# A change to a kernel

A Trainium2 kernel in raw Bass. Each change is traced through the code before it is run; then its result is given, and at the end why.

## The inputs

From the reference program:

~~~python
D_MODEL = 1024
BATCH = 1
SEQ = 256
DEPTH = 1
NSA_HEADS = 8
NSA_KV_GROUPS = 2
NSA_HPG = NSA_HEADS // NSA_KV_GROUPS
NSA_HEAD_DIM = 64
CMP_BLOCK = 32
CMP_STRIDE = 16
CMP_HIDDEN = 256
SLC_BLOCK = 64
SLC_COUNT = 16
WINDOW = 512
Q_BLOCK = 128
ROPE_THETA = 500000.0
ROPE_DIM = NSA_HEAD_DIM // 4
RET_HEADS = 4
RET_HEAD_DIM = 128
RET_CHUNK = 128
RET_ROT_BASE = 10000.0
MLP_HIDDEN = 4 * D_MODEL
NORM_EPS = 1e-6
NEG = -1e30
BIG = 1e30
NSA_Q_W = NSA_HEADS * NSA_HEAD_DIM
NSA_KV_W = NSA_KV_GROUPS * NSA_HEAD_DIM
RET_W = RET_HEADS * RET_HEAD_DIM
IN_SIZES = (NSA_Q_W, NSA_KV_W, NSA_KV_W, NSA_KV_W, NSA_KV_W, NSA_KV_W, NSA_KV_W, 3 * NSA_HEADS,
            RET_W, RET_W, RET_W, RET_W, D_MODEL, D_MODEL)
IN_WIDTH = sum(IN_SIZES)
MEM_LEN = 256
EPS = 1e-6
CHUNK = 64
SSD_D_INNER = D_MODEL
SSD_HEAD_DIM = 64
SSD_HEADS = SSD_D_INNER // SSD_HEAD_DIM
SSD_GROUPS = 2
SSD_STATE = 128
SSD_CONV = 4
SSD_CONV_CH = SSD_D_INNER + 2 * SSD_GROUPS * SSD_STATE
DT_MIN = 1e-3
def setup_inputs(seed=0):
    out = dict(first_inputs(seed))
    for name, value in second_inputs(seed + 1).items():
        if name != "x":
            out[name + "_2"] = value
    return out
def setup_inputs(seed=0):
    import zlib
    import numpy as np
    out = dict(_drawn_inputs(seed))
    spreads = {}
    factors = {'norm_mix': 2.808,
     'cmp_pos_k': 8.0,
     'cmp_pos_v': 2.811,
     'norm_mix_2': 2.838,
     'ssd_conv_b_2': 4.543,
     'ssd_norm_2': 5.445,
     'gla_b_a_2': 8.0,
     'gla_norm_2': 8.0,
     'norm_xattn_2': 8.0,
     'norm_mem_2': 8.0,
     'norm_ffn_2': 12.1,
     'norm_final_2': 8.011,
     'ssd_D_2': 8.0}
    for name, (base, spread) in spreads.items():
        noise = np.random.default_rng([zlib.crc32(name.encode()), seed]).standard_normal(out[name].shape)
        drawn = base * np.exp(spread * noise) if base else spread * noise
        out[name] = __import__('jax').numpy.asarray(drawn.astype(out[name].dtype))
    for name, factor in factors.items():
        out[name] = (out[name] * factor).astype(out[name].dtype)
    return out
~~~

## The kernel

This version passes the check below. Parts that the changes do not touch are left out, as marked.

~~~python
import math
from collections import deque, namedtuple
from contextlib import ExitStack
import numpy as np
import concourse.bass as bass
import concourse.mybir as mybir
F32 = mybir.dt.float32
F32R = mybir.dt.float32r
I32 = mybir.dt.int32
ALU = mybir.AluOpType
ACT = mybir.ActivationFunctionType
AX = mybir.AxisListType
P = 128
# ... lines 14 to 19 left out
ROOM = 28102
NEVER = 1 << 30
CONSTS = dict(upper=128, after=128, causal=128, cmask=30, crow=2, decay=1024, inv=72, keep=256, strips=30, own=8)
COLS = dict(norm_mix=8, norm_mlp=8, norm_mix_2=8, ssd_norm_2=8, gla_norm_2=2, norm_xattn_2=8, norm_mem_2=8,
            norm_ffn_2=8, conv_w=48, conv_b=12, gla_b=4, pe_k=16, pe_v=16)
ROWS = dict(norm_final=1024, norm_final_2=1024, ssd_dt_bias_2=16, ssd_A_log_2=16, ssd_D_2=16)
MIX, MLP, MIX2, MEM, XATTN, FFN = range(6)
SEMS = (
    "x0", "x1", "ident", "consts", "cols", "rows", "pos", "w1k", "w1v", "w2k", "w2v", "wa2", "mem", "out",
    "pe", "hi", "lo",
    "act_step", "dve_step", "pool_step",
# ... lines 31 to 37 stand in the diff
)
Group = namedtuple("Group", "bank at use")
class Tile:
    def __init__(self, i, srcs, k, n, raw, h, l, load):
        self.i, self.srcs, self.k, self.n = i, srcs, k, n
        self.raw, self.h, self.l = raw, h, l
        self.slot, self.load = i % RAW, load
        self.release = None
def offsets(sizes):
    at, out = 0, {}
# ... lines 48 to 51 left out
def bc(v, axis, shape):
    return v.unsqueeze(axis).to_broadcast(shape)
def halves(v):
    return v.rearrange("p (s n) -> p s n", s=2)
def chunks(v, n):
    return v.rearrange("p (c n) -> p c n", c=n)
class Room:
    def __init__(self, tensor, at):
        self.tensor, self.at = tensor, at
# ... lines 61 to 64 left out
def build(nc, a, out):
    with ExitStack() as ctx:
# ... lines 67 to 73 left out
        ident_, junk, half, ssq = sbuf("ident", [P, P]), sbuf("junk", [P, D]), sbuf("half", [P, 16]), sbuf("ssq", [P, 256])
        rows_rstd = sbuf("rows_rstd", [P, 256])
        final_col = sbuf("final_col", [P, 16])
        ident = ident_[:, :]
        with nc.sbuf_tensor("room", [P, ROOM], F32) as room:
            pass
        room_r = sbuf("room_r", [P, ROOM], F32R)
        psum = ctx.enter_context(nc.psum_tensor("ps", [P, 8, 512], F32))
        s = {n: ctx.enter_context(nc.semaphore("s_" + n)) for n in SEMS}
        landed = [ctx.enter_context(nc.semaphore(f"s_landed{i}")) for i in range(RAW)]
        taken = [ctx.enter_context(nc.semaphore(f"s_taken{b}")) for b in range(8)]
# ... lines 85 to 89 left out
        upper, after = const("upper"), const("after")
        def f32(at, n):
            return room[:, at:at + n]
        def pair(at, c):
            return [room_r[:, at + i * 256 * c:at + (i + 1) * 256 * c].rearrange("p (c n) -> p c n", c=c)
# ... lines 95 to 119 left out
        half_of = lambda g: slice(64 * g, 64 * g + 64)
# ... lines 121 to 152 left out
        decay = chunks(const("decay"), 4)
        rss, rrs = stat(8), stat(8)
        ups = [pair(4096 + 1024 * i, 2) for i in range(4)]
        tmps = [chunks(f32(8192 + 512 * i, 512), 2) for i in range(4)]
        r2 = Room(room, 8192)
        craw = chunks(r2.take(3108), 12)
# ... lines 159 to 168 stand in the diff
        gq = chunks(r2.take(1024), 4)
        gk_all = r2.take(1024)
        gk = chunks(gk_all, 4)
        gv = r2.take(2048).rearrange("p (t n) -> p t n", t=2)
        a1T = r2.take(256)
        xs_all = r2.take(2048)
        at_sig = r2.at - 1024
        xs = xs_all.rearrange("p (t n) -> p t n", t=2)
        X = r2.take(2048).rearrange("p (t n) -> p t n", t=2)
        Xd = r2.take(1024)
# ... lines 179 to 185 stand in the diff
        oT = pair(8192, 8)
        gr = f32(12288, 2048).rearrange("p (t n) -> p t n", t=2)
        la, bcum = (chunks(zs_all[:, i:i + 1024], 4) for i in (0, 1024))
        kt_ = la
        kh = chunks(xs_all[:, 0:1024], 4)
        sig2 = chunks(f32(at_sig, 4096), 16)
        ST = [chunks(v, 4) for v in (gk_all[:, 0:512], gk_all[:, 512:1024], CB_all[:, 0:512])]
        ke, qe = (chunks(r2.take(512), 4) for _ in range(2))
        dec = r2.take(16)
        dec3 = dec.rearrange("p (h c) -> p h c", c=4)
# ... lines 196 to 210 left out
        where = {}
# ... lines 212 to 214 left out
        def tensor(e):
            count, uses, fifo, seen = 0, [0] * 8, deque(range(8)), {}
            def need(sem, n):
                if seen.get(id(sem), 0) < n:
                    seen[id(sem)] = n
                    e.wait_ge(sem, n)
            def out_of(*names):
                for name in names:
                    need(taken[where[name].bank], where[name].use)
            def bank():
                b = fifo.popleft()
                uses[b] += 1
                if uses[b] > 1:
                    need(taken[b], uses[b] - 1)
                return b
# ... lines 230 to 237 left out
            def done(inst):
                nonlocal count
                count += 1
                inst.then_inc(s["pe"], 1)
                return count
            def ends(inst, name, b):
                where[name] = Group(b, done(inst), uses[b])
                fifo.append(b)
# ... lines 246 to 258 left out
            def group(ps, pairs):
                for i, (l, r) in enumerate(pairs):
                    last = e.matmul(ps, l, r, start=i == 0, stop=i == len(pairs) - 1)
                return last
            def fm(name, w, c0, cn, hT, ready, first=0, paired=False):
                K = w.shape[0] // P
                for q0 in range(256 * first, cn, 256):
# ... lines 266 to 282 left out
                    ends(last, (name, q0 // 256), b)
# ... lines 284 to 329 left out
            def step(n=1):
                for _ in range(n):
                    next(fill, None)
# ... lines 333 to 453 left out
            C = psum[:, b, 0:240].rearrange("p (t i n) -> p t i n", t=2, i=4)
# ... lines 455 to 521 left out
            for p in range(8):
# ... lines 523 to 540 left out
                if p % 4 == 3:
                    ends(last, ("O", t), ob)
# ... lines 543 to 551 left out
            def mlp(u, n, up, w_down):
                own = [bank() for _ in range(4)]
                def down(q, h):
# ... lines 555 to 557 left out
                    for t in range(2):
                        ps, tok = psum[:, own[2 * h + t], :], slice(t * P, t * P + P)
# ... lines 560 to 564 left out
                        if q == n - 1:
                            ends(last, (("down", u), h, t), own[2 * h + t])
# ... lines 567 to 594 left out
            def conv():
# ... lines 596 to 602 left out
            conv()
# ... lines 604 to 608 left out
            for t in range(2):
                last = e.transpose(psum[:, b, 16 * t:16 * t + 16], a1T[32:48, t * P:t * P + P], ident[32:48, 32:48])
            ends(last, "dt", b)
            conv()
            step(2)
            conv()
            step(2)
            conv()
            step(2)
            for t in range(2):
                for q in range(2):
                    need(s["silu"], 2 * q + 2)
                    turn(("xs", t, q), [cv[:, 4 * q + j, t * P:t * P + P] for j in range(4)])
# ... lines 622 to 629 stand in the diff
                b = bank()
# ... lines 631 to 640 stand in the diff
                nonlocal yb
                t, q = quads[i]
                g = q // 2
                if q % 2 == 0:
                    yb = bank()
                need(s["E"], i + 1)
                need(s["X"], t + 1)
                for h in range(4):
                    o = 256 * (q % 2) + 64 * h
                    last = group(psum[:, yb, o:o + 64], [(E[i % 3][:, h, :], X[:, t, 256 * q + 64 * h:256 * q + 64 * h + 64])])
# ... lines 651 to 653 left out
                ends(last, ("y", t, g), yb)
                where["diag", i] = where["y", t, g]
                if t:
                    b = bank()
                    need(s["Xd"], 1)
                    out_of(("CB", g))
                    ends(group(psum[:, b, :], [(CB[:, g, P:256], Xd[:, 512 * g:512 * g + 512])]), ("yx", g), b)
# ... lines 661 to 669 stand in the diff
                step()
                diag(i)
                if i < 6:
                    step()
                if i in (2, 4, 6):
                    y_out(*((0, 0), (0, 1), (1, 0))[i // 2 - 1])
# ... lines 676 to 679 left out
            for i in range(2):
                b = bank()
                for c in range(2):
                    h = 2 * i + c
                    last = group(psum[:, b, 256 * c:256 * c + 256], [(wa2[:, h * P:h * P + P], a1T[0:16, :])])
                ends(last, ("la", i), b)
# ... lines 686 to 689 left out
            for t in range(2):
                b = bank()
                c0, c1 = 2 * t * 64, 2 * t * 64 + 64
                for h in range(4):
                    o = psum[:, b, h * P:h * P + P]
                    group(o[0:64, 0:64], [(kt_[:, h, c0:c1], gq[:, h, c0:c1])])
                    group(o[0:64, 64:P], [(kh[:, h, c0:c1], gq[:, h, c1:c1 + 64])])
                    last = group(o[64:P, :], [(kt_[:, h, c1:c1 + 64], gq[:, h, c0:c1 + 64])])
                ends(last, ("ST", t), b)
# ... lines 699 to 701 left out
            for h in range(4):
                last = group(psum[:, b, h * P:h * P + P], [(ke[:, h, :], qe[:, h, :])])
            ends(last, "ST2", b)
# ... lines 705 to 710 left out
            for j in range(4):
                t, i = divmod(j, 2)
                b = bank()
                for c in range(2):
# ... lines 715 to 718 left out
                    last = group(psum[:, b, 256 * c:256 * c + 256], pairs)
                ends(last, ("o", j), b)
# ... lines 721 to 739 left out
            for h in range(4):
                b = bank()
                out_of(("qx", h), ("mk", h))
                for t in range(2):
                    last = group(psum[:, b, 256 * t:256 * t + 256],
                                 [(qx[:, 2 * h + c, t * P:t * P + P], mkT[:, 2 * h + c, :]) for c in range(2)])
                ends(last, ("xS", h), b)
# ... lines 747 to 755 left out
            for h in range(4):
# ... lines 757 to 760 left out
                for c in range(2):
                    f = 256 * h + 128 * c
                    last = group(psum[:, b, 256 * c:256 * c + 256], [(mv[:, i, f:f + P], pxT[:, h, i, :]) for i in range(2)])
                ends(last, ("ox", h), b)
# ... lines 765 to 776 left out
        def scalar(e):
            hi, steps, behind, behind_at = 0, 0, iter(()), NEVER
            def step(inst):
                nonlocal steps
                steps += 1
                inst.then_inc(s["act_step"], 1)
            def settle():
                e.wait_ge(s["act_step"], steps)
            def round_tile():
# ... lines 786 to 790 left out
                e.activation(t.h, t.raw, ACT.Copy).then_inc(s["hi"], 1)
                hi += 1
            def until(v):
                nonlocal behind_at
                while True:
                    tile_at = gives_back(hi) if hi < len(tiles) else NEVER
                    if min(tile_at, behind_at) >= v:
                        return
                    if behind_at <= tile_at:
                        behind_at = next(behind, NEVER)
                    else:
                        round_tile()
# ... lines 803 to 807 left out
            def full(name):
                until(where[name].at)
                e.wait_ge(s["pe"], where[name].at)
            def emptied(inst, name):
                inst.then_inc(taken[where[name].bank], 1)
            def out_of(name):
                e.wait_ge(taken[where[name].bank], where[name].use)
# ... lines 815 to 818 left out
            def sum_of(v, t, q, u):
# ... lines 820 to 824 left out
                e.activation(junk[:, h:h + 512], v[:, t, 512 * q:512 * q + 512], ACT.Square, accum_out=sums[sq_of[u]][t][q],
                             scale=1 / 32).then_inc(s["sumsq"], 1)
            def rounds(u, q, eager=False):
                for t in range(2):
# ... lines 829 to 832 left out
                    e.activation(dst_of[u][0][:, 4 * q:4 * q + 4, t * P:t * P + P],
                                 chunks(big[:, t, 512 * q:512 * q + 512], 4), ACT.Copy).then_inc(s["xT_hi"], 1)
            def mixed(u, sig):
                for q in range(4):
                    full((("second", u), q))
                    e.wait_ge(s["mix"], 4 * u + q + 1)
                    e.activation(mixT[u][0][:, 2 * q:2 * q + 2, :], sig[:, 8 + 2 * q:10 + 2 * q, :], ACT.Copy).then_inc(s["mix_hi"], 1)
# ... lines 840 to 894 left out
            def tm_out(dst, name, blocks, u, f=ACT.Copy):
                for blk in range(blocks):
                    for t in range(2):
# ... lines 898 to 900 left out
                        e.activation(dst[:, t, 512 * blk:512 * blk + 512], psum[:, g.bank, :], f,
                                     scale=scaled(u, t)).then_inc(taken[g.bank], 1)
# ... lines 903 to 926 left out
            for c in range(2):
                inst = e.activation(hid[1][:, c, :].rearrange("p (g i n) -> p g i n", g=2, i=4),
# ... lines 929 to 935 left out
            for g in range(2):
                r, c = half_of(g), slice(15 * g, 15 * g + 15)
                inst = e.activation(kTc[r, c], psum[r, where["kTc"].bank, c], ACT.Copy)
# ... lines 939 to 944 left out
            e.activation(pc2, pc2, ACT.Exp).then_inc(s["pc_exp"], 1)
            def scores(p):
# ... lines 947 to 952 left out
                for g in range(2):
                    S = halves(psum[:, where["S", p, g].bank, 0:2 * nk])
                    for br in range(2):
                        n = 2 * g + br
                        inst = e.activation(probs_of(p)[:, g, br, :], S[:, br, :], ACT.Exp, bias=nmax[:, p, n:n + 1],
                                            scale=0.125, accum_out=psums[:, p, n:n + 1])
                        if br == 0:
                            step(inst)
                        else:
                            emptied(inst, ("S", p, g))
# ... lines 963 to 973 left out
            for p in range(8):
# ... lines 975 to 985 left out
                if p in (5, 7):
                    t = (p - 5) // 2
                    full(("retT", t))
                    e.activation(retT[0][:, :, t * P:t * P + P], chunks(psum[:, where["retT", t].bank, :], 4),
                                 ACT.Copy).then_inc(s["retT_hi"], 1)
                if p % 4 == 3:
                    t = p // 4
                    full(("O", t))
                    e.activation(nsaT[0][:, :, t * P:t * P + P], chunks(psum[:, where["O", t].bank, :], 4),
                                 ACT.Copy).then_inc(s["oT_hi"], 1)
                if p < 7:
                    probs_T(p + 1)
            until(where["sig", 7].at + 1)
# ... lines 999 to 1001 left out
            def up(q):
                full(("up", q))
                r = tmps[q % 4]
                e.activation(r, halves(psum[:, where["up", q].bank, :]), ACT.Relu).then_inc(s["up"], 1)
                if q >= 4:
                    until(where["down", 0, q - 4].at)
                    e.wait_ge(s["pe"], where["down", 0, q - 4].at)
                out_of(("up", q))
                e.activation(ups[q % 4][0], r, ACT.Copy).then_inc(s["up_hi"], 1)
# ... lines 1011 to 1013 left out
            for q in range(2):
                for t in range(2):
                    e.wait_ge(s["z"], 2 * q + t + 1)
                    c = slice(512 * q, 512 * q + 512)
                    e.activation(big[:, t, c], z[:, t, c], ACT.Square, accum_out=zsums[t][q], scale=1 / 32).then_inc(s["zsq"], 1)
            def silu(q):
                e.wait_ge(s["conv"], 2 * q + 2)
                v = cv[:, 2 * q:2 * q + 2, :]
                e.activation(v, v, ACT.Silu).then_inc(s["silu"], 1)
            def conv_in(q):
                full(("cv", q))
                out_of(("cv", q))
                for i in (2 * q, 2 * q + 1):
                    e.activation(cv[:, i, :], craw[:, i, 0:256], ACT.Identity, scale=cw[:, i, 0:1],
                                 bias=col("conv_b")[:, i:i + 1]).then_inc(s["conv_in"], 1)
# ... lines 1029 to 1032 left out
            until(where["spread", MIX2].at)
            put_behind(projections2())
            e.wait_ge(s["pad"], 1)
            conv_in(0)
            conv_in(1)
            until(where["cv", 2].at + 2)
            for t in range(2):
                e.wait_ge(s["zrstd"], t + 1)
                e.activation(x[:, t, :], z[:, t, :], ACT.Copy, scale=rstd[sq_of[MIX2]][t]).then_inc(s["y"], 1)
            conv_in(2)
            e.wait_ge(s["rows"], 80)
            e.activation(Aexp, row("ssd_A_log_2"), ACT.Exp).then_inc(s["Aexp"], 1)
            full("dt")
            e.wait_ge(s["soft_e"], 1)
            e.activation(e_, e_, ACT.Exp).then_inc(s["soft_exp"], 1)
            conv_in(3)
            silu(0)
            silu(1)
            conv_in(4)
            silu(2)
            conv_in(5)
            for q in range(3, 6):
                silu(q)
# ... lines 1056 to 1070 stand in the diff
                e.activation(yT[0][:, 4 * g:4 * g + 4, t * P:t * P + P], chunks(xs[:, t, 512 * g:512 * g + 512], 4),
                             ACT.Copy).then_inc(s["yT_hi"], 1)
            seg(0)
            seg(1)
            for i in range(8):
                if i + 2 < 8:
                    seg(i + 2)
# ... lines 1078 to 1089 left out
            until(where["la", 1].at + 2)
            e.wait_ge(s["la_min"], 1)
            step(e.activation(tmpg, tmpg, ACT.Exp))
            settle()
            e.activation(tmpg, tmpg, ACT.Ln, bias=1.0).then_inc(s["la_ln"], 1)
            until(where["la", 1].at + 4)
            e.wait_ge(s["bcum"], 4)
            e.activation(tmpg, bcum, ACT.Exp, scale=1 / 16).then_inc(s["bexp"], 1)
            e.activation(kt_, bcum, ACT.Exp, scale=-1 / 16).then_inc(s["bexp"], 1)
            until(where["la", 1].at + 5)
            e.wait_ge(s["klast"], 1)
            e.activation(kh, kh, ACT.Exp, scale=1 / 16).then_inc(s["khexp"], 1)
            e.activation(dec.unsqueeze(2), bcum.rearrange("p h (c n) -> p (h c) n", c=4)[:, :, 63:64], ACT.Exp,
                         scale=1 / 16).then_inc(s["dec"], 1)
            until(max(where["r", 1, 1].at + 1, where["la", 1].at + 6))
# ... lines 1105 to 1110 left out
            def o_T(j):
# ... lines 1112 to 1114 left out
                e.activation(oT[0][:, c0:c0 + 4, t * P:t * P + P], chunks(gr[:, t, 512 * (j % 2):512 * (j % 2) + 512], 4),
                             ACT.Copy).then_inc(s["oT2_hi"], 1)
# ... lines 1117 to 1126 left out
            until(where["sig2", 7].at + 3)
# ... lines 1128 to 1135 left out
            for h in range(4):
                full(("xS", h))
                e.wait_ge(s["px_max"], h + 1)
                for t in range(2):
                    inst = e.activation(px[:, t, h, :], psum[:, where["xS", h].bank, 256 * t:256 * t + 256], ACT.Exp,
                                        bias=xm[:, 2 * h + t:2 * h + t + 1], scale=x_scale[:, t:t + 1],
                                        accum_out=xden[:, 2 * h + t:2 * h + t + 1])
                    if t == 0:
                        step(inst)
                    else:
                        emptied(inst, ("xS", h))
# ... lines 1147 to 1150 left out
            for h in range(4):
# ... lines 1152 to 1154 left out
                e.activation(oxT[0][:, 2 * h:2 * h + 2, :], halves(psum[:, where["ox", h].bank, :]),
                             ACT.Copy).then_inc(s["ox_hi"], 1)
            residual("xo", FFN)
            until(where["spread", FFN].at)
            for q in range(11):
                full(("gate", q))
                out_of(("gate", q))
                e.activation(tmps[q % 4], tmps[q % 4], ACT.Silu).then_inc(s["gated"], 1)
# ... lines 1163 to 1166 left out
                e.activation(ups[q % 4][0], tmps[q % 4], ACT.Copy).then_inc(s["up_hi"], 1)
# ... lines 1168 to 1170 left out
        def vector(e):
            lo, steps, behind, behind_at = 0, 0, iter(()), NEVER
            def step(inst):
                nonlocal steps
                steps += 1
                inst.then_inc(s["dve_step"], 1)
            def settle():
                e.wait_ge(s["dve_step"], steps)
            def rest_of_tile():
# ... lines 1180 to 1182 left out
                e.tensor_tensor(t.l, t.raw, t.h.bitcast(F32), ALU.subtract).then_inc(s["lo"], 1)
                lo += 1
            def until(v):
                nonlocal behind_at
                while True:
                    tile_at = gives_back(lo) if lo < len(tiles) else NEVER
                    if min(tile_at, behind_at) >= v:
                        return
                    if behind_at <= tile_at:
                        behind_at = next(behind, NEVER)
                    else:
                        rest_of_tile()
# ... lines 1195 to 1199 left out
            def full(name):
                until(where[name].at)
                e.wait_ge(s["pe"], where[name].at)
            def emptied(inst, name):
                inst.then_inc(taken[where[name].bank], 1)
            def out_of(name):
                e.wait_ge(taken[where[name].bank], where[name].use)
            def bank_of(name):
                return psum[:, where[name].bank, :]
            def tt(o, i0, i1, op):
                return e.tensor_tensor(o, i0, i1, op)
            def ts(o, i, s1, op0, s2=None, op1=None):
                return e.tensor_scalar(o, i, s1, s2, op0) if op1 is None else e.tensor_scalar(o, i, s1, s2, op0, op1)
            def stt(o, i, sc, i1, op0, op1):
                return e.scalar_tensor_tensor(out=o, in0=i, scalar=sc, in1=i1, op0=op0, op1=op1)
            def rest(src, dst, hi_sem, n, done_sem):
                e.wait_ge(s[hi_sem], n)
                tt(dst[1], src, dst[0].bitcast(F32), ALU.subtract).then_inc(s[done_sem], 1)
# ... lines 1218 to 1232 left out
            def residual(name, u, factor=None, factor_in=None, n=0):
                for q in range(2):
                    for t in range(2):
# ... lines 1236 to 1238 left out
                        if factor is None:
                            inst = tt(x[:, t, c], bank_of((name, q, t)), x[:, t, c], ALU.add)
                        else:
                            e.wait_ge(s[factor_in], n + t + 1)
                            inst = stt(x[:, t, c], bank_of((name, q, t)), factor[:, t:t + 1], x[:, t, c], ALU.mult, ALU.add)
# ... lines 1244 to 1266 left out
            def gated(u, sig):
# ... lines 1268 to 1274 left out
            def mixed(u, sig):
                until(where[("first", u), 3].at + 1)
                for q in range(4):
# ... lines 1278 to 1282 left out
                    tt(g, g, f, ALU.add).then_inc(s["mix"], 1)
# ... lines 1284 to 1323 left out
            def rotate(o1, o2, i1, i2, c, sn, shape, sem):
# ... lines 1325 to 1335 left out
                tt(o1, v[0], v[1], ALU.subtract).then_inc(s[sem], 1)
                tt(o2, v[2], v[3], ALU.add).then_inc(s[sem], 1)
# ... lines 1338 to 1361 left out
            for i, pe_col in enumerate(("pe_k", "pe_v")):
# ... lines 1363 to 1366 left out
                tt(win_b[i][:, 0:480].rearrange("p (j g c) -> p j g c", j=16, g=2), src,
                   col(pe_col).unsqueeze(2).unsqueeze(3).to_broadcast([P, 16, 2, 15]), ALU.add).then_inc(s["windows"], 1)
# ... lines 1369 to 1377 left out
            C = bank_of("cmp")[:, 0:240].rearrange("p (t i g c) -> p t g i c", t=2, i=4, g=2)
            for t in range(2):
                for g in range(2):
                    inst = stt(pc[:, t, 4 * g:4 * g + 4, :], C[:, t, g, :, :], 0.125,
# ... lines 1382 to 1390 left out
            tt(pc2, pc2, bc(mxc, 2, [P, 16, 15]), ALU.subtract).then_inc(s["pc_sub"], 1)
# ... lines 1392 to 1399 left out
            tt(pc2, pc2, cf.to_broadcast([P, 16, 15]), ALU.mult).then_inc(s["pc"], 1)
# ... lines 1401 to 1403 left out
            def scores(p):
# ... lines 1405 to 1407 left out
                S = both(p, nk)
# ... lines 1409 to 1412 left out
                step(e.tensor_reduce(mx.rearrange("p (g b) -> p g b", g=2), S, AX.X, ALU.max))
                settle()
                ts(mx, mx, -0.125, ALU.mult).then_inc(s["nmax"], 1)
            def weigh(p):
# ... lines 1417 to 1426 left out
                tt(v, v, bc(sm, 2, [P, 4, P * (t + 1)]), ALU.mult).then_inc(s["weighed"], 1)
# ... lines 1428 to 1430 left out
            for p in range(8):
                if p in (5, 7):
# ... lines 1433 to 1436 left out
                    tt(ro, ro, bc(rrs[:, 4 * t:4 * t + 4], 2, [P, 4, P]), ALU.mult).then_inc(s["ret"], 2)
# ... lines 1438 to 1441 left out
                if p in (2, 3):
                    for h in (2 * p - 4, 2 * p - 3):
                        full(("RS", h))
                        step(tt(RS[:, h, 0:256], bank_of(("RS", h))[:, 0:256], decay[:, h, :], ALU.mult))
                        emptied(tt(RS[:, h, 256:384], bank_of(("RS", h))[:, 256:384], decay[:, h, 0:P], ALU.mult), ("RS", h))
                if p in (4, 6):
# ... lines 1448 to 1452 left out
                    emptied(tt(ro, chunks(bank_of(("RO", t)), 4), ro, ALU.mult), ("RO", t))
                if p in (5, 7):
                    t = (p - 5) // 2
                    until(where["retT", t].at)
                    e.wait_ge(s["retT_hi"], t + 1)
                    h_, l_ = place(retT, 0, t)
                    emptied(tt(l_, chunks(bank_of(("retT", t)), 4), h_.bitcast(F32), ALU.subtract), ("retT", t))
                if p % 4 == 3:
                    t = p // 4
                    until(where["O", t].at)
                    e.wait_ge(s["oT_hi"], t + 1)
                    h_, l_ = place(nsaT, 0, t)
                    emptied(tt(l_, chunks(bank_of(("O", t)), 4), h_.bitcast(F32), ALU.subtract), ("O", t))
            mixed(0, sig1)
            residual("wo", MLP)
            for q in range(16):
# ... lines 1469 to 1471 left out
                emptied(stt(r, halves(bank_of(name)), 0.0, r, ALU.max, ALU.mult), name)
# ... lines 1473 to 1478 left out
            def conv_in(q):
                until(where["cv", q].at)
                next(into_craw, None)
            def conv(q):
                c = 2 * q
                e.wait_ge(s["conv_in"], c + 2)
                at = {}
                for j in range(1, 4):
                    for i in (c, c + 1):
                        if j > 1:
                            e.wait_ge(s["dve_step"], at[i])
                        inst = stt(cv[:, i, :], craw[:, i, j:j + 256], cw[:, i, j:j + 1], cv[:, i, :], ALU.mult, ALU.add)
                        if j < 3:
                            step(inst)
                            at[i] = steps
                        else:
                            inst.then_inc(s["conv"], 1)
            conv_in(0)
            conv_in(1)
            full("a1dt")
            emptied(tt(a1T[0:48, :], bank_of("a1dt")[0:48, 0:256], rows_rstd[0:48, :], ALU.mult), "a1dt")
            conv(0)
            conv_in(2)
            until(where["cv", 2].at + 2)
            conv(1)
            full("dt")
            emptied(tt(dt3, bank_of("dt")[:, 0:32].rearrange("p (t h) -> p t h", t=2),
                       bc(row("ssd_dt_bias_2"), 1, [P, 2, 16]), ALU.add), "dt")
            out_of("dt")
            stt(e_, dt_, -1.0, dt_, ALU.mult, ALU.min).then_inc(s["soft_e"], 1)
# ... lines 1509 to 1514 stand in the diff
            step(e.reciprocal(s_, s_))
            settle()
            step(tt(s_, s_, e_, ALU.mult))
            settle()
            step(tt(s2_, s_, s_, ALU.mult))
            settle()
            step(ts(p_, s2_, 1 / 17, ALU.mult))
            for n in (15, 13, 11, 9, 7, 5, 3):
                settle()
                step(stt(p_, p_, 1 / n, s2_, ALU.add, ALU.mult))
            settle()
            step(stt(p_, p_, 1.0, s_, ALU.add, ALU.mult))
            settle()
            step(ts(p_, p_, 2.0, ALU.mult))
            settle()
            step(stt(dt_, dt_, 0.0, p_, ALU.max, ALU.add))
            settle()
            e.wait_ge(s["Aexp"], 1)
            stt(a3, dt3, -1.0, bc(Aexp, 1, [P, 2, 16]), ALU.mult, ALU.mult).then_inc(s["a"], 1)
            conv_in(4)
            conv(4)
# ... lines 1536 to 1561 stand in the diff
            for g in range(2):
                name = ("CB", g)
                full(name)
                v = bank_of(name)
                step(tt(CB[:, g, 0:P], v[:, 0:P], upper, ALU.mult))
# ... lines 1567 to 1577 stand in the diff
                if i % 2 == 0:
                    return
                c, j = slice(512 * g, 512 * g + 512), 2 * t + g
                y = xs[:, t, c]
                step(tt(by_head(y), by_head(y), bc(row("ssd_D_2")[:, 8 * g:8 * g + 8], 2, [P, 8, 64]), ALU.mult))
                full(("y", t, g))
                settle()
                emptied(tt(y, bank_of(("y", t, g)), y, ALU.add), ("y", t, g))
                if t:
                    x1 = X[:, 1, c]
                    full(("yx", g))
                    emptied(tt(by_head(x1), by_head(bank_of(("yx", g))), bc(e1[:, 8 * g:8 * g + 8], 2, [P, 8, 64]),
# ... lines 1590 to 1592 left out
                    step(tt(y, y, x1, ALU.add))
# ... lines 1594 to 1601 left out
            def y_T(t, g):
# ... lines 1603 to 1605 left out
                tt(v, chunks(bank_of(name), 4), bc(col("ssd_norm_2")[:, 4 * g:4 * g + 4], 2, [P, 4, P]),
                   ALU.mult).then_inc(s["yT_gain"], 1)
                e.wait_ge(s["yT_hi"], n)
                h_, l_ = place(yT, 4 * g, t)
                tt(l_, v, h_.bitcast(F32), ALU.subtract).then_inc(s["yT"], 1)
                e.sem_inc(taken[where[name].bank], 1)
# ... lines 1612 to 1619 stand in the diff
                if i in (2, 4, 6):
                    y_T(*((0, 0), (0, 1), (1, 0))[i // 2 - 1])
            y_T(1, 1)
            e.wait_ge(s["yT"], 4)
            def gates2():
                yield from fm_out(sig2, "sig2", 8)
                yield from gated(1, sig2)
            put_behind(gates2())
            for i in range(2):
                name = ("la", i)
                full(name)
                for c in range(2):
                    h = 2 * i + c
                    inst = ts(la[:, h, :], bank_of(name)[:, 256 * c:256 * c + 256], col("gla_b")[:, h:h + 1], ALU.add)
                    if c:
                        emptied(inst, name)
                    else:
                        step(inst)
# ... lines 1638 to 1640 left out
            stt(tmpg, la, -1.0, la, ALU.mult, ALU.min).then_inc(s["la_min"], 1)
            until(where["la", 1].at + 2)
            e.wait_ge(s["la_ln"], 1)
            step(stt(la, la, 0.0, tmpg, ALU.min, ALU.subtract))
            settle()
            for h in range(4):
                e.tensor_tensor_scan(bcum[:, h, :], const("keep"), la[:, h, :], 0.0, ALU.mult, ALU.add).then_inc(s["bcum"], 1)
            by_chunk = lambda v: v.rearrange("p h (c n) -> p (h c) n", c=4)
            until(where["la", 1].at + 4)
            e.wait_ge(s["bexp"], 1)
            out_of(("gq", 1))
            stt(gq, gq, P ** -0.5, tmpg, ALU.mult, ALU.mult).then_inc(s["qt"], 1)
# ... lines 1653 to 1656 left out
            tt(by_chunk(kh), by_chunk(bcum)[:, :, 63:64].to_broadcast([P, 16, 64]), by_chunk(bcum),
               ALU.subtract).then_inc(s["klast"], 1)
            until(where["la", 1].at + 5)
            e.wait_ge(s["khexp"], 1)
            tt(kh, kh, gk, ALU.mult).then_inc(s["kh"], 1)
            e.wait_ge(s["dec"], 1)
            e.wait_ge(s["kh"], 1)
            tt(ke[:, :, 0:64], kh[:, :, 0:64], dec3[:, :, 1:2].to_broadcast([P, 4, 64]), ALU.mult).then_inc(s["e2"], 1)
            e.tensor_copy(ke[:, :, 64:P], kh[:, :, 64:P]).then_inc(s["e2"], 1)
            e.wait_ge(s["qt"], 1)
            tt(qe[:, :, 64:P], gq[:, :, 192:256], dec3[:, :, 2:3].to_broadcast([P, 4, 64]), ALU.mult).then_inc(s["e2"], 1)
            e.tensor_copy(qe[:, :, 0:64], gq[:, :, P:192]).then_inc(s["e2"], 1)
            for t in range(2):
                full(("ST", t))
                emptied(tt(ST[t], chunks(bank_of(("ST", t)), 4), bc(upper, 1, [P, 4, P]), ALU.mult), ("ST", t))
            full("ST2")
            emptied(e.tensor_copy(ST[2], chunks(bank_of("ST2"), 4)), "ST2")
            def o_T(j):
# ... lines 1675 to 1677 left out
                gain = col("gla_norm_2").unsqueeze(1).unsqueeze(3).to_broadcast([P, 2, 2, P])
                by_two = lambda v: v.rearrange("p (i j n) -> p i j n", i=2, j=2)
                emptied(tt(by_two(o), by_two(bank_of(name)), gain, ALU.mult), name)
                rest(chunks(o, 4), place(oT, c0, t), "oT2_hi", j + 1, "oT2")
            for j in range(4):
# ... lines 1683 to 1687 left out
                emptied(tt(o, bank_of(name), o, ALU.mult), name)
                out_of(name)
                e.wait_ge(s["o_rstd"], j + 1)
                tt(o.rearrange("p (h n) -> p h n", h=2), o.rearrange("p (h n) -> p h n", h=2),
                   bc(grs[:, 2 * j:2 * j + 2], 2, [P, 2, 256]), ALU.mult).then_inc(s["o_out"], 1)
# ... lines 1693 to 1703 left out
            for h in range(4):
                full(("xS", h))
                mx = xm[:, 2 * h:2 * h + 2]
                step(e.tensor_reduce(mx, halves(bank_of(("xS", h))), AX.X, ALU.max))
# ... lines 1708 to 1714 left out
                tt(px[:, :, h, :], px[:, :, h, :], bc(d, 2, [P, 2, 256]), ALU.mult).then_inc(s["px"], 1)
# ... lines 1716 to 1722 left out
            for q in range(11):
# ... lines 1724 to 1728 left out
                e.wait_ge(s["gated"], q + 1)
# ... lines 1730 to 1732 left out
            for t in range(2):
# ... lines 1734 to 1736 left out
                ts(r, s0, s1, ALU.add, EPS, ALU.add).then_inc(s["last_sum"], 1)
                e.wait_ge(s["rstd"], 2 * nth_rstd["final"] + t + 1)
                for q in range(2):
                    c = slice(512 * q, 512 * q + 512)
                    stt(x[:, t, c], x[:, t, c], r, row("norm_final_2")[:, c], ALU.mult, ALU.mult).then_inc(s["out_rows"], 1)
            assert lo == len(tiles)
        block.vector(vector)
        def gpsimd(e):
            steps = 0
            def step(inst):
                nonlocal steps
                steps += 1
                inst.then_inc(s["pool_step"], 1)
            def settle():
                e.wait_ge(s["pool_step"], steps)
# ... lines 1752 to 1760 left out
            def spread(u, r, after):
                if after:
                    e.wait_ge(taken[where[after].bank], where[after].use)
                for t in range(2):
                    e.tensor_copy(rows_rstd[:, t * P:t * P + P], r[t].to_broadcast([P, P])).then_inc(s["spread"], 1)
# ... lines 1766 to 1796 left out
            e.memset(craw[:, :, 0:3], 0.0).then_inc(s["pad"], 1)
# ... lines 1798 to 1837 left out
        def sync(e):
            xin = a["x"].rearrange("b (t p) d -> p (b t) d", p=P)
            e.dma_start(ident, a["ident"]).then_inc(s["ident"], 16)
# ... lines 1841 to 1917 left out
~~~

## The check

Each version is built for the chip and then run in the instruction-level simulator with its race detector on. The run must end, and the outputs must be finite and agree with the reference within bounds. A version can fail by a data race, a semaphore race, a deadlock, NaN or inf, wrong values, a read of memory that it has not written, or a refusal by the build. The simulator fills memory that was never written with NaN and refuses most reads of bytes that still belong to an earlier tile.

## Change 1, to the kernel above

~~~diff
--- before.py
+++ after.py
@@ -31,7 +31,7 @@
     "final_col", "gain2", "sumsq", "zsq", "rstd", "z", "zrstd", "mlp_rstd", "x_scale", "spread", "xT_hi", "xT", "y",
     "red", "trig", "q_rot", "r_rot", "gsig", "again", "no_keys", "win_end", "windows", "pc_sub", "pc_exp", "pc", "nmax", "weighed",
     "ret_sq", "ret_rstd", "ret", "oT_hi", "retT_hi", "gates", "mix", "mix_hi", "mixT", "up", "up_hi", "upT",
-    "pad", "conv_in", "conv", "silu", "gated", "Aexp", "dt", "soft_e", "soft", "soft_exp", "a", "X", "Xd", "La", "E",
+    "pad", "conv_in", "conv", "silu", "gated", "Aexp", "dt", "soft_e", "soft", "soft_exp", "a", "a_twice", "sel", "cs_hi", "decays", "X", "Xd", "E",
     "y_sq", "y_sum", "y_rstd", "y_out", "yT_gain", "yT_hi", "yT", "la", "la_min", "la_ln", "bcum", "bexp", "qt", "kt",
     "klast", "khexp", "kh", "dec", "e2", "r", "o_sum", "o_rstd", "o_out", "oT2_hi", "oT2",
     "px_max", "px", "ox_hi", "last_sum", "out_rows",
@@ -159,10 +159,13 @@
         cv = chunks(r2.take(3072), 12)
         cw = col("conv_w").rearrange("p (c k) -> p c k", k=4)
         small = r2.take(256)
-        dt_, e_, s_, s2_, p_, aa = (small[:, 32 * i:32 * i + 32] for i in range(6))
+        dt_, e_, s_, s2_, p_, sums_ = (small[:, 32 * i:32 * i + 32] for i in range(6))
         Aexp, e1, d0 = (small[:, 192 + 16 * i:208 + 16 * i] for i in range(3))
         dt3 = dt_.rearrange("p (t h) -> p t h", t=2)
-        a3 = aa.rearrange("p (t h) -> p t h", t=2)
+        twice = f32(8192, 256).rearrange("p (t c) -> p t c", t=2)
+        a3 = twice[:, :, 0:16]
+        sums3 = sums_.rearrange("p (t h) -> p t h", t=2)
+        cs, sel = room_r[:, 8448:8704], room_r[:, 8704:8720]
         at_zs = r2.at
         zs_all = r2.take(2048)
         zs = zs_all.rearrange("p (t n) -> p t n", t=2)
@@ -179,7 +182,7 @@
         CB_all = r2.take(768)
         CB = CB_all.rearrange("p (g n) -> p g n", g=2)
         rot = [chunks(f32(8192 + 512 * i, 512), 4) for i in range(6)]
-        La, E = rot[0:3], rot[3:6]
+        E = rot[3:6]
         quads = [(t, q) for t in range(2) for q in range(4)]
         yss, yrs = stat(4), stat(4)
         yT = pair(4096, 8)
@@ -622,8 +625,13 @@
             b = bank()
             need(s["a"], 1)
             need(s["consts"], 16)
-            group(psum[:, b, 0:16], [(upper, a3[:, 1, :])])
-            ends(group(psum[:, b, 16:32], [(after, a3[:, 0, :])]), "dec", b)
+            group(psum[:, b, 0:32], [(upper, a3)])
+            ends(group(psum[:, b, 32:48], [(after, a3[:, 0, :])]), "dec", b)
+            b = bank()
+            need(s["a_twice"], 1)
+            for t in range(2):
+                last = group(psum[:, b, t * P:t * P + P], [(twice[:, t, :], upper)])
+            ends(last, "cs", b)
             step()
             need(s["silu"], 6)
             for g in range(2):
@@ -631,10 +639,13 @@
                 group(psum[:, b, 0:256], [(cv[:, 8 + g, 0:P], cv[:, 10 + g, :])])
                 ends(group(psum[:, b, 256:384], [(cv[:, 8 + g, P:256], cv[:, 10 + g, P:256])]), ("CB", g), b)
             def seg(i):
+                t, q = quads[i]
                 b = bank()
-                need(s["La"], i + 1)
+                out_of("cs")
+                need(s["sel"], 1)
                 for h in range(4):
-                    last = group(psum[:, b, h * P:h * P + P], [(La[i % 3][:, h, :], upper)])
+                    last = group(psum[:, b, h * P:h * P + P], [(sel[:, 4 * q + h:4 * q + h + 1].to_broadcast([P, P]),
+                                                               cs[:, t * P:t * P + P])])
                 ends(last, ("seg", i), b)
             yb = None
             def diag(i):
@@ -661,9 +672,10 @@
             def y_out(t, g):
                 need(s["y_out"], 2 * t + g + 1)
                 turn(("yT", t, g), [xs[:, t, 512 * g + P * j:512 * g + P * j + P] for j in range(4)])
+            step()
             seg(0)
             seg(1)
-            step(5)
+            step(4)
             for i in range(8):
                 if i + 2 < 8:
                     seg(i + 2)
@@ -1056,15 +1068,28 @@
             for t in range(2):
                 for q in range(2):
                     copy_out(xs[:, t, 512 * q:512 * q + 512], psum[:, where["xs", t, q].bank, :], ("xs", t, q))
-            full("dec")
-            step(e.activation(e1, psum[:, where["dec"].bank, 0:16], ACT.Exp))
-            emptied(e.activation(d0, psum[:, where["dec"].bank, 16:32], ACT.Exp), "dec")
+            full("cs")
+            e.activation(cs, psum[:, where["cs"].bank, 0:256], ACT.Copy).then_inc(s["cs_hi"], 1)
+            step(e.activation(sums_, psum[:, where["dec"].bank, 0:32], ACT.Copy))
+            step(e.activation(e1, psum[:, where["dec"].bank, 16:32], ACT.Exp))
+            emptied(e.activation(d0, psum[:, where["dec"].bank, 32:48], ACT.Exp), "dec")
+            settle()
             def seg(i):
+                t, q = quads[i]
                 full(("seg", i))
                 if i >= 3:
                     until(where["diag", i - 3].at)
                     e.wait_ge(s["pe"], where["diag", i - 3].at)
-                emptied(e.activation(E[i % 3], chunks(psum[:, where["seg", i].bank, :], 4), ACT.Exp), ("seg", i))
+                for h in range(4):
+                    inst = e.activation(E[i % 3][:, h, :], psum[:, where["seg", i].bank, h * P:h * P + P], ACT.Relu,
+                                        bias=sums3[:, t, 4 * q + h:4 * q + h + 1], scale=-1.0)
+                    if h < 3:
+                        step(inst)
+                    else:
+                        emptied(inst, ("seg", i))
+                settle()
+                out_of(("seg", i))
+                e.activation(E[i % 3], E[i % 3], ACT.Exp, scale=-1.0).then_inc(s["decays"], 1)
             def y_out(t, g):
                 full(("yT", t, g))
                 e.wait_ge(s["yT_gain"], 2 * t + g + 1)
@@ -1509,6 +1534,8 @@
             conv(2)
             conv_in(3)
             conv(3)
+            step(e.memset(twice, 0.0))
+            tt(sel, ident[:, 0:16], ident[:, 32:48], ALU.add).then_inc(s["sel"], 1)
             e.wait_ge(s["soft_exp"], 1)
             step(ts(s_, e_, 2.0, ALU.add))
             settle()
@@ -1536,26 +1563,21 @@
             conv_in(5)
             conv(5)
             e.wait_ge(s["a"], 1)
+            e.tensor_copy(twice[:, :, 32:48], a3).then_inc(s["a_twice"], 1)
             def projections2():
                 yield from fm_out(gq, "gq", 2)
                 yield from fm_out(gk, "gk", 2)
             put_behind(projections2())
-            def seg_in(i):
-                t, q = quads[i]
-                if i >= 3:
-                    until(where["seg", i - 3].at)
-                    e.wait_ge(s["pe"], where["seg", i - 3].at)
-                tt(La[i % 3], bc(after, 1, [P, 4, P]), bc(a3[:, t, 4 * q:4 * q + 4], 2, [P, 4, P]),
-                   ALU.mult).then_inc(s["La"], 1)
-            seg_in(0)
-            seg_in(1)
             by_head = lambda v: v.rearrange("p (h d) -> p h d", d=64)
             for t in range(2):
                 until(where["xs", t, 1].at)
                 out_of(("xs", t, 0))
                 out_of(("xs", t, 1))
                 tt(by_head(X[:, t, :]), by_head(xs[:, t, :]), bc(dt3[:, t, :], 2, [P, 16, 64]), ALU.mult).then_inc(s["X"], 1)
-            until(where["dec"].at)
+            until(where["cs"].at)
+            rows_ = slice(32, 48)
+            e.wait_ge(s["cs_hi"], 1)
+            emptied(tt(cs[rows_, :], bank_of("cs")[rows_, 0:256], cs[rows_, :].bitcast(F32), ALU.subtract), "cs")
             out_of("dec")
             e.wait_ge(s["X"], 1)
             tt(by_head(Xd), by_head(X[:, 0, :]), bc(d0, 2, [P, 16, 64]), ALU.mult).then_inc(s["Xd"], 1)
@@ -1567,11 +1589,10 @@
                 step(tt(CB[:, g, 256:384], v[:, 256:384], upper, ALU.mult))
                 emptied(e.tensor_copy(CB[:, g, P:256], v[:, P:256]), name)
             settle()
-            seg_in(2)
             def seg(i):
                 t, q = quads[i]
                 until(where["seg", i].at)
-                out_of(("seg", i))
+                e.wait_ge(s["decays"], i + 1)
                 tt(E[i % 3], E[i % 3], bc(CB[:, q // 2, 256 * t:256 * t + P], 1, [P, 4, P]), ALU.mult).then_inc(s["E"], 1)
             def diag(i):
                 t, g = i // 4, (i % 4) // 2
@@ -1612,8 +1633,6 @@
             seg(0)
             seg(1)
             for i in range(8):
-                if i + 3 < 8:
-                    seg_in(i + 3)
                 if i + 2 < 8:
                     seg(i + 2)
                 diag(i)
~~~

### Trace

1. Hunks in order.
   - SEMS: "La" goes; "a_twice", "sel", "cs_hi", "decays" come.
   - Layout: `aa` becomes `sums_` (same 32 columns of `small`). `twice` is room 8192..8448, with `a3` its columns 0:16 per t. `cs` is room_r 8448..8704 and `sel` 8704..8720. `La` is dropped; `E = rot[3:6]` is unchanged.
   - PE: "dec" grows to 48 columns, a new group "cs" takes one bank, `seg` becomes a selector matmul, and one `step()` moves ahead of `seg(0)`.
   - ACT: writes `cs` and `sums_`, then four Relu and one Exp per `seg`.
   - DVE: memset of `twice`, build of `sel`, copy to columns 32:48, low part of `cs`, removal of `seg_in`, wait on "decays".

2. Is the algebra the same? Before, seg[j,n] was the sum over k of after[k,j]·a[k]·upper[k,n], that is c_n − c_j for n ≥ j, else 0. Now `(twice[:, t, :], upper)` puts c^T in rows 0:16 and again in rows 32:48, with zeros elsewhere because of the memset. `sel[p,j]` is 1 at p=j and at p=32+j. The matmul therefore gives c_n on every output partition: row j holds the rounded high part, row 32+j the remainder. `ACT.Relu` with `scale=-1.0` and `bias=sums3[:, t, 4q+h]` yields max(c_m − c_n, 0), and Exp with scale −1 yields exp(c_n − c_m) for n ≥ m and 1 for n < m. Those entries meet CB, already multiplied by `upper`. The values match, and the exponent is never positive.

3. Which columns do `e1` and `d0` use? `(upper, a3)` fills t=0 in 0:16 and t=1 in 16:32. `e1` now reads 16:32, the old `upper`·a3[:,1]. `d0` reads 32:48, the `after` product. All three readers agree with the new positions.

4. Does precision suffer? `cs` holds F32R of the sum. DVE then writes `bank_of("cs")[rows_] - cs[rows_].bitcast(F32)` to rows 32:48, so the pair carries the remainder of the rounding. `sums_` comes from the fp32 path. A slightly negative difference on the diagonal is clipped to 0. The error lies far below a typical bound.

5. Are the reused bytes free? craw starts at 8192 with 259 columns per chunk: `twice` lies in chunk 0, `cs` spans chunks 0 and 1, and `sel` spans chunks 1 and 2 (chunk 2 starts at 8710). Chunks 0 to 3 are read by ACT `conv_in(0)` and `conv_in(1)`, and by DVE `conv(0)` and `conv(1)`. The memset comes after `conv(3)`. `conv(1)` waited for "conv_in" ≥ 4, so the ACT reads are complete; the DVE reads precede it in a strict FIFO with further waited steps in between. The GpSimd pad write precedes `conv_in(0)` through "pad". Later `conv_in(4)` and `conv_in(5)` belong to chunks 8 to 11, from 10264 up. These bytes are free.

6. Is `twice` complete before PE reads it? The memset is a `step`, and many `settle()` calls follow before `stt(a3, ...)`, so the write after write is waited. `e.wait_ge(s["a"], 1)` precedes the copy to 32:48, and the PE "cs" group waits for `a_twice` ≥ 1. While PE reads `a3` for "dec", DVE may be writing columns 32:48 and 160:176; PE reads 0:16 and 128:144. The bytes are disjoint, though the spans interleave.

7. Is `ident` available to DVE for `sel`? DVE has passed `full("dt")`, whose transposes on PE used `ident`. The DMA is therefore ordered before it through PE.

8. `cs` handoff. ACT `full("cs")` covers "dec" as well, being the later group. ACT copies all of `cs` and raises "cs_hi"; DVE waits for 1, reads the same bank, writes rows 32:48 and increments `taken`. PE `out_of("cs")` then admits `seg(0)`. The two readers of the bank are ordered, so no bank collision arises. Every DVE operand begins at partition 32, one input in PSUM, which is legal.

9. Loop of `seg`. i=0: ACT issues three stepped Relus and a fourth that empties the bank; `settle()` and `out_of(("seg", 0))` cover all four; the in-place Exp raises "decays" to 1. DVE waits for 1 and multiplies by CB. i=3: E[0] is reused, and ACT waits for diag(0) on "pe", which itself needed "E" ≥ 1, so DVE is finished too. i=7: E[1] is reused after diag(4), with "decays" at 8. The bias `sums_` is guarded by the `settle()` placed before `def seg`. The old `out_of` wait on DVE is replaced by the stronger "decays" wait.

10. Removed waits. `seg_in` waited for PE to leave `La[i % 3]`; that buffer no longer exists. `cs` and `sel` are constant during the loop. `oT` at 8192 overlays them only in the later GLA part, behind PE groups after the last seg.

11. Can a cycle form? DVE posts "a_twice" before X; X needs only xs groups already issued on PE and emptied by ACT. ACT `cs` needs PE "cs", which needs "a_twice". PE `seg(0)` needs the DVE write to `cs`, which DVE reaches before `full(("CB", g))`. The fill `step()` moved between groups is served by `until` in `full` on ACT and DVE, and ACT waits for nothing from DVE between "cs" and `seg(0)`. diag(i−3) is issued one iteration ahead of `seg(i)`. No cycle; the total of steps, 1+4, equals the former 5.

12. Is each operand legal? `sel[...].to_broadcast([P, P])` as stationary operand is a column step of 0, within the −1,023 to 1,024 range that the Trainium skill gives for fast weight loads; F32R meets F32R, and both were written as F32R by ACT or DVE. `(upper, a3)` has a 3-D moving operand of 2×16 against a 32-column output; the element counts agree, and the Trainium skill does not say whether the builder compares ranks. Repeated groups in one bank each begin and end before the next, so cleared bits harm nothing.

13. Weighing. No fault was found in order, values or lifetime. The riskiest access is the write of `sel`, `twice` and `cs` over craw, closed before the memset by the "conv_in" ≥ 4 wait in `conv(1)` for the ACT reads and by the further waited steps for the DVE reads. The remaining doubt is whether the build accepts the 3-D and zero-step matmul operands. A pass is forecast.

Verdict before the run: it passes the check (chance of passing: 82 in 100).

### Result

The version passed the check. It also gave the right result on a Trainium2 chip.

## Why change 1 passed

A near version produced NaN or inf:

~~~text
NonfiniteError: dt.float32@ps_set+2048:[[4096, 128], [1, 128]]_acted has 1179 nonfinite elements, 7.196044921875%
~~~

From that version to this one (the hunks that bear on the fault; 2 others are left out):

~~~diff
--- before.py
+++ after.py
@@ -1071,5 +1071,5 @@
             full("cs")
             e.activation(cs, psum[:, where["cs"].bank, 0:256], ACT.Copy).then_inc(s["cs_hi"], 1)
-            step(e.activation(less, psum[:, where["dec"].bank, 0:32], ACT.Copy, scale=-1.0))
+            step(e.activation(sums_, psum[:, where["dec"].bank, 0:32], ACT.Copy))
             step(e.activation(e1, psum[:, where["dec"].bank, 16:32], ACT.Exp))
             emptied(e.activation(d0, psum[:, where["dec"].bank, 32:48], ACT.Exp), "dec")
@@ -1082,10 +1082,13 @@
                     e.wait_ge(s["pe"], where["diag", i - 3].at)
                 for h in range(4):
-                    inst = e.activation(E[i % 3][:, h, :], psum[:, where["seg", i].bank, h * P:h * P + P], ACT.Exp,
-                                        bias=less3[:, t, 4 * q + h:4 * q + h + 1])
+                    inst = e.activation(E[i % 3][:, h, :], psum[:, where["seg", i].bank, h * P:h * P + P], ACT.Relu,
+                                        bias=sums3[:, t, 4 * q + h:4 * q + h + 1], scale=-1.0)
                     if h < 3:
                         step(inst)
                     else:
                         emptied(inst, ("seg", i))
+                settle()
+                out_of(("seg", i))
+                e.activation(E[i % 3], E[i % 3], ACT.Exp, scale=-1.0).then_inc(s["decays"], 1)
             def y_out(t, g):
                 full(("yT", t, g))
@@ -1590,7 +1593,6 @@
                 t, q = quads[i]
                 until(where["seg", i].at)
-                out_of(("seg", i))
-                stt(E[i % 3], E[i % 3], 1.0, bc(CB[:, q // 2, 256 * t:256 * t + P], 1, [P, 4, P]), ALU.min,
-                    ALU.mult).then_inc(s["E"], 1)
+                e.wait_ge(s["decays"], i + 1)
+                tt(E[i % 3], E[i % 3], bc(CB[:, q // 2, 256 * t:256 * t + P], 1, [P, 4, P]), ALU.mult).then_inc(s["E"], 1)
             def diag(i):
                 t, g = i // 4, (i % 4) // 2
~~~

The easiest place to break was the exponential of differences below the causal line. `a3` is minus `dt3` times `Aexp`, so the running sum c falls along the chunk. For n < m, c_n − c_m is then positive and can exceed what fp32 Exp can hold.

The removed `La` route gave 0 there, because `after` and `upper` masked the sum. The selector matmul does not mask: it puts c_n on every partition. The passing version clamps first: `ACT.Relu` with `bias=sums3[...]`, `scale=-1.0` gives max(c_m − c_n, 0), and `ACT.Exp, scale=-1.0` then stays at or below 1. CB, already multiplied by `upper`, removes the spare ones.

The near version applied `ACT.Exp` straight to the bank with `bias=less3[...]`, and only afterwards took `ALU.min` with 1.0 on DVE. The message reports 1179 nonfinite elements at 7.196%; 1179 / 16384 is that share, so the pattern is one 128 × 128 head block. The name `ps_set` with `_acted` likely means the result of that activation. An inf would have become 1 at the minimum, but the run stopped at the nonfinite result that the message names; the stated check lists "NaN or inf" among the failures. The near version on a chip: not run.

`settle()` and `out_of(("seg", i))` order the Relus before the in-place Exp, and "decays" orders Exp before DVE.

The trace in hindsight. Step 2 decided it: "The exponent is never positive" is the property that the near version lacked. Step 13 nevertheless ranked the reuse of craw as the riskiest access and did not mention overflow, although step 9 did trace the wait chain of the clamped pair. 

The result settles the doubt of step 12: the build accepts the moving operand of 2 × 16 and the zero-step stationary operand. Steps 5, 10 and 11 rested partly on left-out lines: the body behind `into_craw`, the reader of `oT`, and the start of `until`'s helpers.

To carry over. When a masked sum before an exponential is replaced by a plain difference, check the sign of the exponent in the entries that a later mask discards. The clamp must stand before the Exp where the check refuses inf on the way.
